# A change to a kernel

A Trainium2 kernel in raw Bass. Each change is traced through the code before it is run; then its result is given, and at the end why.

## The inputs

From the reference program:

~~~python
D_MODEL = 1024
BATCH = 1
SEQ = 256
DEPTH = 1
SSM_WIDTH = D_MODEL // 2
SSM_GROUP = 16
SSM_GROUPS = SSM_WIDTH // SSM_GROUP
SSM_STATE = 64
DT_MIN = 1e-3
DT_MAX = 1e-1
ATTN_HEADS = 8
HEAD_DIM = 64
ATTN_WIDTH = ATTN_HEADS * HEAD_DIM
MOBA_BLOCK = 256
MOBA_TOPK = 3
Q_CHUNK = 64
ROPE_THETA = 500000.0
ROT_DIM = HEAD_DIM // 4
IN_WIDTH = SSM_WIDTH + 3 * ATTN_WIDTH + 2 * D_MODEL
N_EXPERTS = 32
TOP_K = 4
D_FF = D_MODEL
SWIGLU_LIMIT = 7.0
SWIGLU_ALPHA = 1.702
EXPERT_ROWS = 256
RMS_EPS = 1e-5
kernel_name = 'hybrid_s5_moba_moe_block'
_drawn_inputs = setup_inputs
def setup_inputs(seed: int = 0) -> dict:
    key = jax.random.key(seed)
    ks = jax.random.split(key, 32)
    f32 = jnp.float32
    L, D, G, P, C = DEPTH, D_MODEL, SSM_GROUPS, SSM_STATE, SSM_GROUP
    def nrm(k, shape, scale):
        return jax.random.normal(k, shape, f32) * scale
    u01 = jax.random.uniform(ks[8], (L, G), f32)
    return {
        'x': nrm(ks[0], (BATCH, SEQ, D), 1.0),
        'c': nrm(ks[1], (BATCH, D), 1.0),
        'w_ada': nrm(ks[2], (L, D, 6 * D), D ** -0.5),
        'b_ada': nrm(ks[3], (L, 6 * D), 0.01),
        'g_mix': 1.0 + nrm(ks[4], (L, D), 0.01),
        'w_in': nrm(ks[5], (L, D, IN_WIDTH), D ** -0.5),
        'ssm_a_re': -0.5 + nrm(ks[6], (L, G, P), 0.01),
        'ssm_a_im': math.pi * jnp.arange(P, dtype=f32) + nrm(ks[7], (L, G, P), 0.01),
        'ssm_log_dt': math.log(DT_MIN) + u01 * (math.log(DT_MAX) - math.log(DT_MIN)),
        'ssm_b_re': nrm(ks[9], (L, G, P, C), (2 * C) ** -0.5),
        'ssm_b_im': nrm(ks[10], (L, G, P, C), (2 * C) ** -0.5),
        'ssm_c_re': nrm(ks[11], (L, G, C, P), (2 * P) ** -0.5),
        'ssm_c_im': nrm(ks[12], (L, G, C, P), (2 * P) ** -0.5),
        'ssm_d': nrm(ks[13], (L, SSM_WIDTH), 1.0),
        'w_glu': nrm(ks[14], (L, SSM_WIDTH, 2 * D), SSM_WIDTH ** -0.5),
        'w_attn_o': nrm(ks[15], (L, ATTN_WIDTH, D), ATTN_WIDTH ** -0.5),
        'w_out': nrm(ks[16], (L, D, D), D ** -0.5),
        'g_ffn': 1.0 + nrm(ks[17], (L, D), 0.01),
        'w_router': nrm(ks[18], (L, D, N_EXPERTS), D ** -0.5),
        'b_router': nrm(ks[19], (L, N_EXPERTS), 0.01),
        'w_gu': nrm(ks[20], (L, N_EXPERTS, D, 2 * D_FF), D ** -0.5),
        'b_gu': nrm(ks[21], (L, N_EXPERTS, 2 * D_FF), 0.01),
        'w_down': nrm(ks[22], (L, N_EXPERTS, D_FF, D), D_FF ** -0.5),
        'b_down': nrm(ks[23], (L, N_EXPERTS, D), 0.01),
        'g_final': 1.0 + nrm(ks[24], (D,), 0.01),
    }
def setup_inputs(seed=0):
    import zlib
    import numpy as np
    out = dict(_drawn_inputs(seed))
    spreads = {}
    factors = {'g_mix': 6.193,
     'ssm_a_re': 64.0,
     'ssm_log_dt': 20.947,
     'ssm_b_re': 22.472,
     'ssm_b_im': 32.195,
     'ssm_c_re': 25.152,
     'ssm_c_im': 22.018,
     'b_gu': 40.565,
     'b_down': 56.534,
     'g_final': 33.396,
     'ssm_a_im': 5.989,
     'g_ffn': 6.719,
     'b_router': 6.316}
    for name, (base, spread) in spreads.items():
        noise = np.random.default_rng([zlib.crc32(name.encode()), seed]).standard_normal(out[name].shape)
        drawn = base * np.exp(spread * noise) if base else spread * noise
        out[name] = jnp.asarray(drawn.astype(out[name].dtype))
    for name, factor in factors.items():
        out[name] = (out[name] * factor).astype(out[name].dtype)
    return out
~~~

## The kernel

This version passes the check below. Parts that the changes do not touch are left out, as marked.

~~~python
from contextlib import ExitStack
import numpy as np
import concourse.bass as bass
from concourse import mybir
F32 = mybir.dt.float32
I32 = mybir.dt.int32
ALU = mybir.AluOpType
ACT = mybir.ActivationFunctionType
AX = mybir.AxisListType
P = 128
D = 1024
T = 256
TT = T // P
KD = D // P
W = D // 2
KW = W // P
HEADS, HD = 8, 64
# ... lines 18 to 37 left out
R_C, R_GMIX, R_D, R_ADA, R_WIDE, R_GFFN, R_ALL = 0, 8, 16, 20, 36, 68, 76
RUN = 4
# ... lines 40 to 60 left out
def head_layout(c, g_mix, ssm_d, b_ada, g_ffn, a_re, a_im, log_dt):
# ... lines 62 to 64 left out
    for at, v in ((R_C, c[0]), (R_GMIX, g_mix[0]), (R_D, ssm_d[0]), (R_ADA, b_ada[0, 0:2 * D])):
        cols[:, at:at + v.shape[0] // P] = v.reshape(-1, P).T
    wide = np.concatenate([b_ada[0, 2 * D:6 * D], g_ffn[0]]).reshape(-1, P, RUN)
    cols[:, R_WIDE:R_ALL] = wide.transpose(1, 0, 2).reshape(P, -1)
    for j, v in enumerate((a_re[0], a_im[0], np.repeat(log_dt[0], N))):
        head[:, H_SSM + ST * j:H_SSM + ST * j + ST] = v.reshape(ST, P).T
    return head
def first_layout(w_ada):
    w = w_ada[0, :, 0:2 * D].reshape(2, 4, P, 2, 4, T)
    return np.ascontiguousarray(w.transpose(4, 0, 2, 1, 3, 5).reshape(KD, P, SLOT))
def pair_layout(w_in):
    w = w_in[0, :, 0:2 * W].reshape(4, 2, P, 2 * W)
    return np.ascontiguousarray(w.transpose(0, 2, 1, 3).reshape(4, P, SLOT))
def b_layout(b_re, b_im):
    out = np.zeros((4, 2, C, 2, KW, 2, N), np.float32)
    for r, w in enumerate((b_re, b_im)):
# ... lines 81 to 84 left out
def gate_layout(b_ada):
    out = np.zeros((P, D + W), np.float32)
    out[:, 0:D] = b_ada[0, 2 * D:3 * D]
    for h in range(2):
        out[CAP * h:CAP * h + CAP, D:] = b_ada[0, 5 * D + W * h:5 * D + W * h + W]
    return out
def c_layout(c_re, c_im):
    out = np.zeros((2, N, 2, KW, 4, 2, C), np.float32)
    for r, w in enumerate((c_re, c_im)):
# ... lines 94 to 97 left out
def build(nc, x, w_ada, w_in, w_glu, w_attn_o, w_out, w_router, b_router, w_gu, b_gu, w_down, b_down, g_final,
# ... lines 99 to 105 left out
    x_tok = sb("x_tok", [P, TT, D])
    xn_tok = sb("xn_tok", [P, TT, D])
    hT = sb("hT", [P, KD, T])
    cst = sb("cst", [P, C_BIAS + D])
# ... lines 110 to 115 left out
    stat = sb("stat", [P, 4, TT])
# ... lines 117 to 131 left out
    v_tok = cut(TT * W).rearrange("p (i n) -> p i n", i=TT)
    BT = cut(2 * KW * P).rearrange("p (r m n) -> p r m n", r=2, m=KW)
    CT = cut(2 * KW * P).rearrange("p (r m n) -> p r m n", r=2, m=KW)
    xs = cut(4 * 512).rearrange("p (b r n) -> p b r n", b=2, r=2)
    uT = cut(KW * T).rearrange("p (m t) -> p m t", m=KW)
    gaT = xn_tok[:, :, :].rearrange("p i d -> p (i d)").rearrange("p (m t) -> p m t", m=KD)
# ... lines 138 to 140 left out
    gate_mix, gate_ffn = gates[:, 0:D], gates[:, D:D + D // 2]
# ... lines 142 to 147 left out
    mergedT = esin.rearrange("p s t -> p (s t)")[:, 0:2048].rearrange("p (m t) -> p m t", m=KD)
    ybT = esin.rearrange("p s t -> p (s t)")[:, 2048:4096].rearrange("p (m t) -> p m t", m=KD)
    probs = sb("probs", [P, 6 * P])
    prob = probs[:, :].rearrange("p (h n) -> p h n", h=2)
    probT = gbT.rearrange("p m t -> p (m t)")[:, 1024:1024 + 6 * P].rearrange("p (h n) -> p h n", h=2)
    mx = sb("mx", [P, 2, 8])
    identb, maskb = (condb[:, :, :].rearrange("p k n -> p (k n)").bitcast(BF16)[:, P * j:P * j + P] for j in range(2))
    def xT_bank(k):
        return ps[:, (4, 7)[k % 2], 0:T]
    def x2T_bank(i, k):
        b, n = ((0, k) if k < 4 else (1, k - 4)) if i == 0 else ((4, k) if k < 4 else (1 - k // 6, k % 2))
        return ps[:, b, P * n:P * n + P]
    def wide_order(ap):
        return ap.rearrange("p (a n b) -> p a b n", b=RUN, n=P)
    def down_pair(ap, g):
        return ap.rearrange("p (n q) -> p q n", q=4)[:, 2 * g:2 * g + 2, :]
    def rows_of(ap):
        return ap.rearrange("p (q n) -> p q n", q=2)
    def odd_last(ap):
        return ap.rearrange("p (m b) -> p b m", b=RUN)
    def halves(ap):
        return ap.rearrange("p (b m) -> p b m", b=RUN)
    def stored(k):
        return slice(P * (2 * (k % RUN) + k // RUN), P * (2 * (k % RUN) + k // RUN) + P)
    work = gbT.rearrange("p m t -> p (m t)")[:, 0:10 * ST].rearrange("p (j s) -> p j s", s=ST)
    sprm = sb("sprm", [P, 5, ST])
    def state(j):
        return sprm[:, j, :] if j < 5 else work[:, j - 5, :]
    wide = 2048
    phases_at, mixer_at = (zone[:, 4 * wide * j:4 * wide * j + 4 * wide] for j in range(2))
    merged_at = phases_at[:, 2 * wide:3 * wide]
    xpart = zone[:, 16384:19456].bitcast(BF16).rearrange("p (c i d) -> p c i d", c=3, i=TT)
    hg = gates[:, 1536:2048].rearrange("p (f s) -> p f s", f=KD)
    modrow = gates[:, 1536:2048]
    ada_sum = {1: merged_at, 2: hT.rearrange("p k t -> p (k t)")}
    late = hT.rearrange("p k t -> p (k t)")
    gate, up = (late[:, 512 * j:512 * j + 512] for j in range(2))
    squares = tmp.rearrange("p r n -> p (r n)")
# ... lines 186 to 192 left out
    gfin_row = [a[32 * h:32 * h + 1, :] for h in range(2) for a in (xn_tok[:, 1, 3 * T:4 * T], condb[:, :, :].rearrange("p k n -> p (k n)"))]
    early_rows = [gate_mix, xn_tok[:, 0, :], late[:, D:2 * D]]
    poswt, pickwT = xn_tok[:, 1, 0:2 * T], xn_tok[:, 1, 2 * T:3 * T]
    brow = cst[:, C_BIAS:C_BIAS + D]
# ... lines 197 to 210 left out
    ps = ctx.enter_context(nc.psum_tensor("ps", [P, 8, 512], F32))
# ... lines 212 to 219 left out
    names = """x_in const_in head_in late_in gfin_in out_stored ones_set cond_set sprm_sb c_set gates_in phases modrow_sb modT_up mod1_sb sq1 xn1 xT_up
        hD_sb hA_sb proj_sb bu_up scanned xs_set xs_read rotated turned_up turned_sb sc_up negmax expd probs
        probsT_up probsT_sb o_up o_sb mod2_sb row_up row_sb y_skip gelu sig_ga sig_gb sigb_set ya_set
        yb_used merged out_up x1 sq2 xn2 x2T_up h2_sb logit_up top_set ex_set sel_set pos_up pos_sb pos_half rT_up
# ... lines 224 to 226 left out
        x_split scale1_set turn turned row_max sqsum2 lnD lnA lnP
        cond_half u_up biased_scale ada_used mask_set phase_hi scale2_set hgl_up hgl_sb sums_set""".split()
    S = {n: sem(n) for n in names}
    def linker(eng, s):
        count = [0]
        def link(ins):
            count[0] += 1
            ins.then_inc(s, 1)
            eng.wait_ge(s, count[0])
        return link
    def square(eng, link, n, own):
        a, b = ecos[:, own, n // 2:n // 2 + 1], esin[:, own, n // 2:n // 2 + 1]
        c1, s1 = ecos[:, own, n + 1:n + 2], esin[:, own, n + 1:n + 2]
        link(eng.tensor_tensor(c1, a, a, ALU.mult))
        link(eng.tensor_tensor(s1, b, b, ALU.mult))
        link(eng.tensor_tensor(ecos[:, own, n:n + 1], c1, s1, ALU.subtract))
        link(eng.tensor_tensor(c1, a, b, ALU.mult))
        link(eng.tensor_tensor(esin[:, own, n:n + 1], c1, c1, ALU.add))
    def double(eng, link, n, own, scratch):
        w = min(ST // 2, 512 // n)
        for s in range(own.start, own.stop, w):
# ... lines 248 to 258 left out
    def first_phase(eng, link, own):
        link(eng.memset(ecos[:, own, 0:1], 1.0))
        link(eng.memset(esin[:, own, 0:1], 0.0))
        link(eng.tensor_copy(ecos[:, own, 1:2], sprm[:, 1, own].unsqueeze(2)))
        link(eng.tensor_copy(esin[:, own, 1:2], sprm[:, 2, own].unsqueeze(2)))
# ... lines 264 to 271 left out
    place = {o: n for n, o in enumerate(order)}
# ... lines 273 to 276 left out
    done = {o: n + 1 for n, o in enumerate(use_order)}
    USED = len(use_order)
    def source(kind, n):
# ... lines 280 to 283 left out
        if kind == "ada":
            return ada[:, n % KD:n % KD + 1, 2 * D * (1 + n // KD):2 * D * (2 + n // KD)]
        if kind == "in":
            return win[:, 4 * (n % 2):4 * (n % 2) + 4, W * (n // 2):W * (n // 2) + W]
        if kind == "ao":
            return wao[:, :, W * n:W * n + W]
        if kind == "glu":
            j = (0, 2, 1, 3)[n]
            return glu[:, :, W * j:W * j + W]
# ... lines 293 to 312 left out
    def gu_slot(par, j):
        return gu_slots[2 * par + j // 2].rearrange("p (k n) -> p k n", k=RUN)[:, 2 * (j % 2):2 * (j % 2) + 2, :]
# ... lines 315 to 318 left out
    with nc.Block() as block:
        @block.sync
        def _(sp):
            sp.dma_start(head[:, :], head_in[:, :]).then_inc(S["head_in"], 16)
            sp.dma_start(x_tok[:, :, :], x[0].rearrange("(i p) d -> p i d", p=P)).then_inc(S["x_in"], 16)
# ... lines 324 to 335 left out
            def gu_rows(e):
                return w_gu[0, bass.ds(e, 1)].rearrange("e (a p b) n -> p (e a) b n", p=P, b=RUN)
            def dn_rows(e):
                return w_down[0, bass.ds(e, 1)].rearrange("e (h p q) n -> p (e h) q n", h=2, p=P)
            def load_gu(e, par, a):
                sp.dma_start(gu_slots[2 * par + a].rearrange("p (k n) -> p k n", k=RUN), gu_rows(e)[:, a]).then_inc(gu_in[GU_PIECES * par + 2 * a], 16)
# ... lines 342 to 367 left out
            sp.dma_start(gates[:, 0:D + W], gate_laid[:, :]).then_inc(S["gates_in"], 16)
            half_gu(0, 1, 0), half_gu(0, 1, 1)
            for n in range(place["ada", 8], place["out", 0]):
                load_piece(n)
            sp.wait_ge(w_used, done["ao", 1])
            half_gu(0, 0, 1)
            for n in range(place["out", 0], PRE):
                load_piece(n)
            for j in range(4):
                wait_free(PRE + j)
                half_gu(0, 2 + j // 2, j % 2)
            for j in range(4):
                wait_free(PRE + 4 + j)
                half_dn(j // 2, j % 2)
            sp.wait_ge(S["merged"], 2)
            half_gu(1, 0, 0), half_gu(1, 0, 1), half_gu(1, 1, 1)
            for j in range(4):
# ... lines 385 to 391 stand in the diff
                    sp.wait_ge(S["logit_up"], 4)
                sp.dma_start(early_rows[b], dn_rows(EARLY)[:, 1, 1 + b]).then_inc(early_dn_in, 16)
            def next_gu(i, e, par, part=(0, 1)):
                for a in part:
                    sp.wait_ge(w_used, i * PASS + (USED - 2 * PASS + 2 * a + 2))
                    load_gu(e, par, a)
            def next_dn(i, e, part=range(DN_PIECES)):
                for j in part:
                    sp.wait_ge(w_used, i * PASS + (USED - PASS + GU_PIECES + j + 1))
                    load_dn(e, j)
            def next_fine_gu(e, par, part=range(GU_PIECES)):
                for j in part:
                    sp.wait_ge(w_used, e * PASS + (USED - 2 * PASS + j + 1))
                    fine_gu(e, par, j)
            for e in range(1, FINE):
# ... lines 407 to 453 left out
            for i, h in ((0, 0), (0, 1), (1, 0)):
                own = slice(W * h, W * h + W)
                sp.wait_ge(S["fin_out"], 2 * i + h + 1)
                sp.dma_start(out[0, P * i:P * i + P, own], x_tok[:, i, own]).then_inc(S["out_stored"], 16)
            sp.wait_ge(S["out_stored"], 32 * TT)
        @block.tensor
        def _(pe):
# ... lines 461 to 471 left out
            def first_products(a):
# ... lines 473 to 476 left out
                for kk in range(4):
                    k = 4 * k4 + kk
                    for j in range(4):
                        last = mm(ps[32 * j:32 * j + 32, 5 + quarter % 2, 0:P], condb[:, k, :], w[:, kk, P * j:P * j + P],
# ... lines 481 to 485 left out
            def x_columns(quarter):
# ... lines 487 to 491 left out
                for k in (2 * quarter, 2 * quarter + 1):
                    for i in range(TT):
                        last = nc.tensor.transpose(xT_bank(k)[:, P * i:P * i + P], xn_tok[:, i, P * k:P * k + P], ident)
                last.then_inc(S["xT_up"], 1)
            def pair(g, k):
# ... lines 497 to 505 left out
                else:
                    for i in range(TT):
                        last = mm(ps[:, b + i, :], hT[:, k, P * i:P * i + P], w[:, k % 2, W:2 * W], start=(k == 0), stop=(k == KD - 1))
# ... lines 509 to 515 left out
            def proj(g, h, part=(0, 1, 2, 3), ms=(0, 1, 2, 3)):
# ... lines 517 to 519 left out
                if h == 0 and part[0] == 0:
# ... lines 521 to 530 left out
                for kk in part:
                    k = 4 * h + kk
                    if g <= 3:
                        for i in range(ms[0] // 2, ms[-1] // 2 + 1):
                            last = mm(ps[:, b + i, :], hT[:, k, P * i:P * i + P], w[:, kk, :], start=(k == 0), stop=(k == KD - 1))
                    else:
                        for m in ms:
                            last = mm(ps[:, b + m // 2, (m % 2) * T:(m % 2) * T + T], w[:, kk, P * m:P * m + P], hT[:, k, :],
                                      start=(k == 0 and m % 2 == 0), stop=(k == KD - 1), skip_group_check=True)
                if part[-1] == 3 and ms[-1] == 3:
# ... lines 541 to 567 left out
            def turned_columns(n):
                pe.wait_ge(S["proj_sb"], 2 + n)
                pe.wait_ge(S["rotated"], n + 1)
                for m in range(KW):
                    for i in range(TT):
                        c0 = (m % 2) * T + P * i
                        last = nc.tensor.transpose(ps[:, TURN_BANK[n] + m // 2, c0:c0 + P], (q_tok, k_tok)[n][:, i, P * m:P * m + P], ident)
                last.then_inc(S["turned_up"], 1)
            HEAD_BANK = (2, 3)
            def scores(p):
# ... lines 578 to 583 left out
                for c0, t0, s1 in ((0, 0, P), (P, P, T)):
                    for h in range(2):
                        a = HD * h
                        mm(ps[:, HEAD_BANK[h], c0:c0 + s1], qT[a:a + HD, p, t0:t0 + P], kT[a:a + HD, p, 0:s1], start=(c0 == 0), stop=False,
                           skip_group_check=True)
                for h in range(2):
                    for c0 in (0, 2 * P):
                        last = mm(ps[:, HEAD_BANK[h], c0:c0 + P], identb, maskb, start=False, stop=True, skip_group_check=True)
# ... lines 592 to 641 left out
            def modulation_products(n):
                if n == 1:
                    pe.wait_ge(S["row_sb"], 1)
                pe.wait_ge(S["ada_used"], KD * n)
                pe.wait_ge(S["ones_set"], 1)
                for j in range(2):
                    own = 512 * (2 * (2 - n) + j)
                    last = mm(ps[32 * j:32 * j + 32, MOD_BANK[n], :], ones[:, 0:32], ada_sum[n][:, own:own + 512],
                              start=True, stop=True, skip_group_check=True)
                last.then_inc(S["row_up"], 1)
            def modulation_columns(n):
                pe.wait_ge(S["modrow_sb"], 4 + n)
                for cb in range(4):
                    last = nc.tensor.transpose(ps[:, MOD_BANK[n], CAP * cb:CAP * cb + CAP],
                                               modrow[0:CAP].rearrange("p (n b) -> p b n", b=RUN)[:, cb, :], ident[0:CAP, 0:CAP])
                last.then_inc(S["modT_up"], 1)
            def gate_products(n):
                pe.wait_ge(S["ada_used"], KD * n)
                pe.wait_ge(S["ones_set"], 1)
                for h in range(2):
                    if n == 1:
                        last = mm(ps[:, 6 + h, :], ones[:, :], ada_sum[1][:, 512 * h:512 * h + 512], start=True, stop=True, skip_group_check=True)
                    else:
                        last = mm(ps[CAP * h:CAP * h + CAP, 7, :], ones[:, 0:CAP], ada_sum[2][:, D + 512 * h:D + 512 * h + 512],
                                  start=True, stop=True, skip_group_check=True)
                last.then_inc(S["row_up"], 1)
            for n in range(2):
# ... lines 669 to 673 left out
                for kk in range(KW):
                    pe.wait_ge(S["o_sb"], kk + 1)
                    for m in range(4):
                        last = mm(ps[:, 2 * n + m // 2, (m % 2) * T:(m % 2) * T + T], w[:, kk, P * m:P * m + P], oT[:, kk, :],
                                  start=(kk == 0 and m % 2 == 0), stop=(kk == KW - 1), skip_group_check=True)
# ... lines 679 to 682 left out
            for n, b in enumerate((4, 6, 0, 2)):
# ... lines 684 to 690 left out
                for kk in range(KW):
                    for m in range(4):
                        last = mm(ps[:, b + m // 2, (m % 2) * T:(m % 2) * T + T], w[:, kk, P * m:P * m + P], gluT[:, kk, :],
                                  start=(kk == 0 and m % 2 == 0), stop=(kk == KW - 1), skip_group_check=True)
                    if n == 0 and kk == 1:
                        modulation_products(1)
                    if n == 0 and kk == 2:
                        modulation_columns(1)
                last.then_inc(w_used, 1)
            def fill(n):
                mm(ps[:, 7, 0:n], ident, cst[:, 0:n], start=True, stop=True, skip_group_check=True)
            def gate_up_biases():
                for h in range(2):
                    for b in range(2):
                        own = slice(EXPERTS * b, EXPERTS * b + EXPERTS)
                        mm(ps[CAP * h:CAP * h + CAP, b, :], hotb[own, :], brow[own, 512 * h:512 * h + 512],
                           start=True, stop=False, skip_group_check=True)
            def router_columns(i, ks):
                for k in ks:
                    last = nc.tensor.transpose(x2T_bank(i, k), wide_order(x_tok[:, i, :])[:, k // RUN, k % RUN, :], ident)
                last.then_inc(S["x2T_up"], 1)
            def router(i, ks):
                for k in ks:
                    for h in range(2):
                        a = P * i + CAP * h
                        last = mm(ps[CAP * h:CAP * h + CAP, 5 + i, 0:EXPERTS], hT[:, k, a:a + CAP], wr2[:, k, :],
                                  start=(k == 0), stop=(k == KD - 1), skip_group_check=True)
                if ks[-1] == KD - 1:
                    last.then_inc(S["logit_up"], 1)
# ... lines 720 to 736 left out
            for n in range(4):
                w = slot(take("out", n), 2)
                if n == 0:
                    pe.wait_ge(S["ya_set"], 1)
                pe.wait_ge(S["merged"], 1 if n < 2 else 2)
                if n == 2:
                    modulation_products(2)
                    gate_products(2)
                    router_shift()
                if n == 3:
                    modulation_columns(2)
                for kk in range(2):
                    k = 2 * n + kk
                    for h in range(2):
                        last = mm(ps[:, 4 + h, :], mergedT[:, k, 0:P], w[:, kk, 512 * h:512 * h + 512],
                                  start=(k == 0), stop=(k == KD - 1))
# ... lines 753 to 800 stand in the diff
            pe.wait_ge(S["sel_set"], TT)
            position_sums(tri, 1, 1, False, True).then_inc(S["pos_up"], 1)
            fill(384)
            pe.wait_ge(S["sq2"], 3)
            pe.wait_ge(S["pick_set"], 1)
            for f in range(KD):
                last = mm(ps[:, 2 + f // 4, CAP * (f % 4):CAP * (f % 4) + CAP], xn_tok[:, 1, stored(f)], pick32,
                          start=False, stop=True, skip_group_check=True)
                if f % 4 == 3:
                    last.then_inc(S["hgl_up" if f == 3 else "hg_up"], 1)
            def expert_counts():
                for i in range(TT):
                    for a in range(0, P, EXPERTS):
                        last = mm(ps[a:a + EXPERTS, 6, 0:1], sel[:, i, :], ones[:, 0:1],
                                  start=(i == 0), stop=(i == TT - 1), skip_group_check=True)
                last.then_inc(S["pos_up"], 1)
# ... lines 817 to 823 left out
            def further_items():
                own = slice(3 * EXPERTS, P)
                pe.wait_ge(S["pos_sb"], 2)
                for j, src in enumerate((rt[:, 1], rt[:, 2])):
                    for i in range(TT):
                        last = mm(ps[own, 3, T * j + P * i:T * j + P * i + P], src[:, i, :], ident, start=True, stop=True,
# ... lines 830 to 837 left out
            def item_table():
                own = slice(3 * EXPERTS, P)
                pe.wait_ge(S["hot_set"], 1)
                for i in range(TT):
                    for a in (0, CAP):
                        t = P * i + a
                        mm(ps[a:a + CAP, 4, 16 * i:16 * i + OVER], rowT[:, 0, t:t + CAP], hot[own, 0, EXPERTS:ITEMS], start=True, stop=False,
                           skip_group_check=True)
                        mm(ps[a:a + CAP, 4, 16 * i:16 * i + OVER], ones[own, 0:CAP], hot[own, 1, EXPERTS:ITEMS], start=False, stop=True,
                           skip_group_check=True)
                mm(ps[:, 4, 2 * CAP:2 * CAP + OVER], ones[own, :], hot[own, 1, EXPERTS:ITEMS], start=True, stop=True, skip_group_check=True)
# ... lines 849 to 867 left out
            def spread_final():
                pe.wait_ge(S["gfin_in"], 64)
                for r in range(4):
                    own = slice(32 * (r // 2), 32 * (r // 2) + 1)
                    mm(gfin[r // 2][:, T * (r % 2):T * (r % 2) + T], ones[own, :], gfin_row[r], start=True, stop=True, skip_group_check=True)
            def item(i, par, turn, first=False, last_expert=False, odd=FINE_GU, early=False):
# ... lines 874 to 879 left out
                for j in range(GU_PIECES):
# ... lines 881 to 888 left out
                    for kk in range(2):
                        if last_expert and j == GU_PIECES - 1 and kk == 1:
                            pe.wait_ge(last_gu_in, 16)
                        for b in range(2):
                            for h in range(2):
                                last = mm(ps[CAP * h:CAP * h + CAP, b, :], hg[:, 2 * j + kk, :],
                                          w[:, kk, D * b + 512 * h:D * b + 512 * h + 512],
                                          start=False, stop=(j == GU_PIECES - 1 and kk == 1), skip_group_check=True)
# ... lines 897 to 912 left out
                own = slice(2 * EXPERTS, 3 * EXPERTS)
                for h in range(2):
                    last = mm(ps[CAP * h:CAP * h + CAP, 3, :], hotb[own, :], brow[own, 512 * h:512 * h + 512],
# ... lines 916 to 971 left out
        def _(act):
            link = linker(act, S["lnA"])
            act.wait_ge(S["lnD"], 1)
            link(nc.scalar.activation(stat[:, 1, :], stat[:, 3, :], ACT.Exp))
            act.wait_ge(S["head_in"], 16)
            nc.scalar.activation(cond[:, :], cols[:, R_C:R_C + KD], ACT.Exp, scale=-1.0).then_inc(S["cond_half"], 1)
# ... lines 978 to 982 left out
            nc.scalar.activation(state(7), state(6), ACT.Sin, scale=0.5).then_inc(S["curve_set"], 1)
            act.wait_ge(S["x_in"], 16)
            for i in range(TT):
                link(nc.scalar.activation(hT[:, 4 * i:4 * i + 4, :].rearrange("p k t -> p (k t)"), x_tok[:, i, :], ACT.Square,
                                          accum_out=stat[:, 0, i:i + 1]))
            nc.scalar.activation(stat[:, 1, :], stat[:, 0, :], ACT.Sqrt, bias=stat[:, 3, 0:1], scale=1.0 / D).then_inc(S["sq1"], 1)
# ... lines 989 to 991 left out
            def first_hidden(quarter):
# ... lines 993 to 996 left out
                nc.scalar.activation(hT[:, k, :], xT_bank(k), ACT.Identity,
                                     bias=mod[:, SH1 + k:SH1 + k + 1], scale=scale1[:, k:k + 1]).then_inc(S["hA_sb"], 1)
            def first_modulated(quarter):
# ... lines 1000 to 1002 left out
                for j in range(2):
                    k = 2 * quarter + j
                    nc.scalar.activation(mod[:, SH1 + k:SH1 + k + 1], up[:, j], ACT.Identity,
                                         bias=cols[:, R_ADA + k:R_ADA + k + 1])
                    last = nc.scalar.activation(scale1[:, k:k + 1], up[:, 2 + j], ACT.Identity,
                                                bias=mod[:, SC1 + k:SC1 + k + 1], scale=cols[:, R_GMIX + k:R_GMIX + k + 1])
# ... lines 1009 to 1011 left out
                for j in range(2):
                    k = 2 * quarter + j
                    nc.scalar.activation(hT[:, k, :], xT_bank(k), ACT.Identity, bias=mod[:, SH1 + k:SH1 + k + 1],
                                         scale=scale1[:, k:k + 1]).then_inc(S["hA_sb" if j else "hD_sb"], 1)
# ... lines 1016 to 1031 left out
            def head_pair(p):
                act.wait_ge(S["negmax"], p + 1)
                for h in range(2):
                    for j, (a, b) in enumerate(((0, P), (P, 3 * P))):
                        c = 2 * j + h
                        nc.scalar.activation(prob[:, h, a:b], ps[:, 2 + h, a:b], ACT.Exp, bias=mx[:, p % 2, c:c + 1],
                                             scale=HD ** -0.5, accum_out=mx[:, p % 2, 4 + c:5 + c]).then_inc(S["expd"], 1)
                act.wait_ge(S["sums_set"], p + 1)
                for h in range(2):
                    for j, (a, b) in enumerate(((0, P), (P, 3 * P))):
                        c = 4 + 2 * j + h
                        nc.scalar.activation(prob[:, h, a:b], prob[:, h, a:b], ACT.Copy, scale=mx[:, p % 2, c:c + 1]).then_inc(S["probs"], 1)
# ... lines 1044 to 1054 left out
            for p, dst in enumerate((gaT[:, 0:4, :], gaT[:, 4:8, :], gbT[:, 0:4, :])):
# ... lines 1056 to 1061 left out
            act.dma_start(wr.rearrange("p (a b) e -> p a (b e)", b=RUN), w_router[0].rearrange("(a p b) e -> p a (b e)", p=P, b=RUN)).then_inc(S["late_in"], 16)
            act.dma_start(brt[:, :], b_router.to_broadcast([P, EXPERTS])).then_inc(S["late_in"], 16)
            for j in range(2):
                act.dma_start(brow[EXPERTS * j:EXPERTS * j + EXPERTS, :], b_gu[0, :, D * j:D * j + D]).then_inc(S["late_in"], 16)
# ... lines 1066 to 1084 left out
            sigmoid_b(1)
            row_copy(2)
            act.wait_ge(S["x1"], 1)
            nc.scalar.activation(squares, x_tok[:, 0, :], ACT.Square, accum_out=stat[:, 0, 0:1]).then_inc(S["sqsum2"], 1)
            act.wait_ge(S["sqsum2"], 1)
            nc.scalar.activation(stat[:, 1, 0:1], stat[:, 0, 0:1], ACT.Sqrt, bias=stat[:, 3, 0:1], scale=1.0 / D).then_inc(S["sq2"], 1)
            act.wait_ge(S["x2T_up"], 1)
            nc.scalar.copy(hT[:, 0:4, 0:P], ps[:, 0, :].rearrange("p (k t) -> p k t", k=4)).then_inc(S["h2_sb"], 1)
            act.wait_ge(S["rstd_set"], 1)
            nc.scalar.activation(halves(xpart[:, 0, 0]), odd_last(x_tok[:, 0, :]), ACT.Copy, scale=stat[:, 2, 0:1]).then_inc(S["xh_set"], 1)
            act.wait_ge(S["xr_set"], 1)
            nc.scalar.copy(xpart[:, 1, 0], xn_tok[:, 0, :]).then_inc(S["xm_set"], 1)
            act.wait_ge(S["x1"], 2)
            nc.scalar.activation(squares[:, 0:512], x_tok[:, 1, 0:512], ACT.Square, accum_out=mx[:, 0, 0:1]).then_inc(S["sqsum2"], 1)
            act.wait_ge(S["sqsum2"], 2)
            nc.scalar.activation(mx[:, 0, 2:3], mx[:, 0, 0:1], ACT.Identity, bias=stat[:, 3, 0:1], scale=1.0 / D).then_inc(S["sqsum2"], 1)
# ... lines 1101 to 1111 stand in the diff
            nc.scalar.copy(xpart[:, 0, 1], xn_tok[:, 1, :]).then_inc(S["xh_set"], 1)
            for i in range(TT):
                act.wait_ge(S["top_set"], i + 1)
                nc.scalar.activation(rt[:, 3, i, :], lg[:, i, :], ACT.Exp, bias=rs[:, i, 0:1]).then_inc(S["ex_set"], 1)
            act.wait_ge(S["xr_set"], 2)
            nc.scalar.copy(xpart[:, 1, 1], xn_tok[:, 1, :]).then_inc(S["xm_set"], 1)
            act.wait_ge(S["rT_up"], 1)
            nc.scalar.copy(brow[3 * EXPERTS:P, 0:2 * T], ps[3 * EXPERTS:P, 3, :]).then_inc(S["rT_sb"], 1)
            act.wait_ge(S["x_split"], TT)
            for r in range(4):
                act.dma_start(gfin_row[r], g_final[T * r:T * r + T].rearrange("(a d) -> a d", a=1)).then_inc(S["gfin_in"], 16)
            def item(i, first=False):
                for g in range(2):
                    pair = slice(2 * P * g, 2 * P * g + 2 * P)
                    act.wait_ge(S["gated"], i * 2 + (g + 1))
                    nc.scalar.activation(sig[:, pair], gate[:, pair], ACT.Sigmoid, scale=ALPHA).then_inc(S["sig_set"], 1)
# ... lines 1128 to 1133 left out
                    act.wait_ge(S["x_split"], TT)
                else:
                    act.wait_ge(S["pwT_set"], i)
                nc.scalar.copy(poswt, ps[:, 5, :]).then_inc(S["pw_sb"], 1)
            item(0, first=True)
            with act.Fori(1, EXPERTS) as i:
                item(i)
            act.wait_ge(S["item_sb"], 5)
            count = act.value_load(icnt[0:1, 0:1], min_val=EXPERTS, max_val=ITEMS)
            with act.If(count > EXPERTS):
                with act.Fori(EXPERTS, ITEMS) as i:
                    with act.If(i < count):
                        item(i)
            nc.scalar.activation(stat[:, 1, :], stat[:, 3, :], ACT.Sqrt).then_inc(S["sq3"], 1)
            act.wait_ge(S["sq3"], 1)
# ... lines 1149 to 1155 stand in the diff
            act.wait_ge(last_out, 1)
            act.dma_start(out[0, P:T, W:D], x_tok[:, 1, W:D]).then_inc(S["out_stored"], 16)
        @block.gpsimd
        def _(pool):
            nc.gpsimd.memset(ones[:, :], 1.0).then_inc(S["ones_set"], 1)
            link = linker(pool, S["lnP"])
            pool.wait_ge(S["sprm_sb"], 1)
            first_phase(nc.gpsimd, link, HIGH)
            for n in (2, 4, 8, 16, 32):
                square(nc.gpsimd, link, n, HIGH)
                double(nc.gpsimd, link, n, HIGH, (xs[:, 0, 0], xs[:, 0, 1]))
            square(nc.gpsimd, link, T // 4, HIGH)
            double(nc.gpsimd, link, T // 4, HIGH, (xs[:, 0, 0], xs[:, 0, 1]))
            square(nc.gpsimd, link, T // 2, HIGH)
            pool.wait_ge(S["phases"], 1)
# ... lines 1171 to 1193 left out
        def _(dve):
            link = linker(dve, S["lnD"])
            V = nc.vector
            link(V.memset(stat[:, 3, :], EPS))
# ... lines 1198 to 1208 left out
            def modT(bank):
                return ps[:, bank, 0:4 * CAP].rearrange("p (c j r) -> p c j r", c=4, j=2)[:, :, :, 0]
# ... lines 1211 to 1223 left out
            for part in parts + [rest]:
                link(V.scalar_tensor_tensor(state(6), state(8), -float(part), state(6), ALU.mult, ALU.add))
# ... lines 1226 to 1234 left out
            def normalized():
                dve.wait_ge(S["sq1"], 1)
                link(V.reciprocal(stat[:, 2, :], stat[:, 1, :]))
                for i in range(TT):
                    V.tensor_scalar(xn_tok[:, i, :], x_tok[:, i, :], stat[:, 2, i:i + 1], None, ALU.mult).then_inc(S["xn1"], 1)
# ... lines 1240 to 1282 left out
            def weighted_c():
                cr, ci = (sprm[:, j, :].unsqueeze(2).to_broadcast([P, ST, 2 * C]) for j in (3, 4))
                c0, c1 = (CT[:, r].rearrange("p m (s c) -> p (m s) c", s=4) for r in range(2))
                t0, t1 = (tmp[:, r, :].rearrange("p (s c) -> p s c", s=ST) for r in range(2))
                link(V.tensor_tensor(t0, c1, ci, ALU.mult))
                link(V.tensor_tensor(t1, c0, ci, ALU.mult))
                link(V.tensor_tensor(c0, c0, cr, ALU.mult))
                link(V.tensor_tensor(c1, c1, cr, ALU.mult))
                V.tensor_tensor(c0, c0, t0, ALU.subtract).then_inc(S["c_set"], 1)
# ... lines 1292 to 1311 left out
            def recurrence(j):
# ... lines 1313 to 1330 left out
                for r, turned in enumerate((bi, br)):
# ... lines 1332 to 1337 left out
            def largest(p):
                b = p % 2
                dve.wait_ge(S["sc_up"], p + 1)
                V.tensor_reduce(mx[:, b, 0:2], ps[:, 2:4, 0:P], AX.X, ALU.max).then_inc(S["row_max"], 1)
                V.tensor_reduce(mx[:, b, 2:4], ps[:, 2:4, P:3 * P], AX.X, ALU.max).then_inc(S["row_max"], 1)
                dve.wait_ge(S["row_max"], 2 * p + 2)
                V.tensor_scalar(mx[:, b, 0:4], mx[:, b, 0:4], -HD ** -0.5, None, ALU.mult).then_inc(S["negmax"], 1)
            def inverse_sums(p):
                b = p % 2
                dve.wait_ge(S["expd"], 4 * p + 4)
                V.reciprocal(mx[:, b, 4:8], mx[:, b, 4:8]).then_inc(S["sums_set"], 1)
# ... lines 1349 to 1390 left out
            def merge(h):
# ... lines 1392 to 1400 left out
                link(V.tensor_tensor(mergedT[:, m4, :], yaT[:, m4, :], gaT[:, m4, :], ALU.mult))
                V.tensor_tensor(mergedT[:, m4, :], mergedT[:, m4, :], ybT[:, m4, :], ALU.add).then_inc(S["merged"], 1)
# ... lines 1403 to 1409 left out
            V.tensor_tensor(gate_mix, ps[:, 6:8, :].rearrange("p b n -> p (b n)"), gate_mix, ALU.add).then_inc(S["row_sb"], 1)
            ada_part(8), ada_part(9)
            modulation(1)
            for a in range(10, 13):
                ada_part(a)
            merge(0)
            for a in range(13, 16):
                ada_part(a)
            merge(1)
            dve.wait_ge(S["logit_up"], 1)
            V.tensor_tensor(shift_row, ps[0:1, 3, 0:EXPERTS], brt[0:1, :], ALU.add).then_inc(shift_set, 1)
            modulation(2)
            dve.wait_ge(S["late_in"], 80)
            V.tensor_tensor(wr2, wr, scale2[:, :].unsqueeze(2).to_broadcast([P, KD, EXPERTS]), ALU.mult).then_inc(S["xn2"], 1)
            V.tensor_copy(hot[:, 0, 0:EXPERTS], cst[:, C_ID32:C_ID32 + EXPERTS]).then_inc(S["pos_sb"], 1)
            dve.wait_ge(S["pos_sb"], 1)
            def add_rows_of(i, n, width, banks):
                part = slice(n, n + width)
                scr = xn_tok[:, i, part]
                link(V.tensor_tensor(scr, banks, gate_mix[:, part], ALU.mult))
                V.tensor_tensor(x_tok[:, i, part], x_tok[:, i, part], scr, ALU.add).then_inc(S["x1"], 1)
            def inverse(i):
                dve.wait_ge(S["sq2"], i + 1)
                V.reciprocal(stat[:, 2, i:i + 1], stat[:, 1, i:i + 1]).then_inc(S["rstd_set"], 1)
                dve.wait_ge(S["rstd_set"], i + 1)
            sel, pos, wgt, ex, eq, run = (rt[:, j] for j in range(6))
            def chosen(i):
                dve.wait_ge(S["logit_up"], i + 3)
                link(V.scalar_tensor_tensor(lg[:, i, :], ps[:, 5 + i, 0:EXPERTS], stat[:, 2, i:i + 1], brt[:, :], ALU.mult, ALU.add))
                link(V.max(top[:, i, :], lg[:, i, :]))
                t4 = top[:, i, TOPK - 1:TOPK]
                link(V.tensor_scalar(sel[:, i, :], lg[:, i, :], t4, None, ALU.is_gt))
                link(V.tensor_reduce(rs[:, i, 1:2], sel[:, i, :], AX.X, ALU.add))
                link(V.tensor_scalar(rs[:, i, 1:2], rs[:, i, 1:2], -1.0, float(TOPK), ALU.mult, ALU.add))
                link(V.tensor_scalar(eq[:, i, :], lg[:, i, :], t4, None, ALU.is_equal))
                link(V.tensor_tensor_scan(run[:, i, :], ones[:, 0:EXPERTS], eq[:, i, :], 0.0, ALU.mult, ALU.add))
                link(V.scalar_tensor_tensor(eq[:, i, :], run[:, i, :], rs[:, i, 1:2], eq[:, i, :], ALU.is_le, ALU.mult))
                V.tensor_tensor(sel[:, i, :], sel[:, i, :], eq[:, i, :], ALU.add).then_inc(S["sel_set"], 1)
                dve.wait_ge(S["sel_set"], i + 1)
# ... lines 1449 to 1458 left out
            V.tensor_tensor(gate_ffn, ps[:, 7, :], gate_ffn, ALU.add).then_inc(S["row_sb"], 1)
            dve.wait_ge(S["row_sb"], 1)
            dve.wait_ge(S["out_up"], 1)
            add_rows_of(0, 0, D, ps[:, 4:6, :].rearrange("p b n -> p (b n)"))
            dve.wait_ge(S["logit_up"], 2)
            link(V.tensor_copy(brt[:, :], ps[:, 3, 2 * EXPERTS:3 * EXPERTS]))
            dve.wait_ge(S["x2T_up"], 1)
            V.tensor_copy(hT[:, 4:8, 0:P], ps[:, 1, :].rearrange("p (k t) -> p k t", k=4)).then_inc(S["xn2"], 1)
            inverse(0)
            dve.wait_ge(S["ones_set"], 1)
            chosen(0)
            dve.wait_ge(S["out_up"], 2)
            add_rows_of(1, 0, 512, ps[:, 6, :])
            dve.wait_ge(S["xh_set"], 1)
            V.scalar_tensor_tensor(halves(xn_tok[:, 0, :]), odd_last(x_tok[:, 0, :]), stat[:, 2, 0:1], halves(xpart[:, 0, 0]),
# ... lines 1474 to 1484 stand in the diff
            counted(1)
            V.tensor_scalar(pick32, slots, posI[:, 1, 0:1], None, ALU.is_equal).then_inc(S["pick_set"], 1)
            for i in range(TT):
                V.tensor_scalar(rs[:, i, 0:1], top[:, i, 0:1], -1.0, None, ALU.mult).then_inc(S["top_set"], 1)
            link(V.tensor_copy(pos, posI[:, :, 0:EXPERTS]))
            def first_modulated(half):
                f4 = slice(4 * half, 4 * half + 4)
                dve.wait_ge(S["hg_up" if half else "hgl_up"], 1)
                V.tensor_tensor(hg[:, f4, :], ps[:, 2 + half, 0:T].rearrange("p (f s) -> p f s", f=4),
                                scale2[:, f4].unsqueeze(2).to_broadcast([P, 4, CAP]), ALU.mult).then_inc(S["hg_half" if half else "turn"], 1)
                if half:
                    dve.wait_ge(S["hg_half"], 1)
                else:
                    dve.wait_ge(S["turn"], 4 * 2 * KW + 1)
                V.tensor_tensor(hg[:, f4, :], hg[:, f4, :], mod[:, SH2 + 4 * half:SH2 + 4 * half + 4].unsqueeze(2).to_broadcast([P, 4, CAP]),
# ... lines 1500 to 1503 left out
            V.tensor_tensor(xn_tok[:, 1, :], xn_tok[:, 1, :], xpart[:, 0, 1], ALU.subtract).then_inc(S["xr_set"], 1)
# ... lines 1505 to 1518 left out
            V.tensor_tensor(xpart[:, 2, 1], xn_tok[:, 1, :], xpart[:, 1, 1], ALU.subtract).then_inc(S["x_split"], 1)
# ... lines 1520 to 1548 left out
            def add_rows(i, t, bank=6):
                for h in range(2):
                    dve.wait_ge(S["comb_up"], i * 4 + (2 * t + h + 1))
                    V.tensor_tensor(x_tok[:, t, 512 * h:512 * h + 512], x_tok[:, t, 512 * h:512 * h + 512], ps[:, bank + h, :],
# ... lines 1553 to 1588 left out
            dve.wait_ge(S["row_sb"], 2)
# ... lines 1590 to 1603 left out
            V.tensor_tensor(ysb, x_tok[:, 1, W:D], gfin[1], ALU.mult).then_inc(last_scaled, 1)
            dve.wait_ge(S["sq3"], 2)
            link(V.reciprocal(stat[:, 2, 0:1], stat[:, 1, 0:1]))
            for h in range(2):
                own = slice(W * h, W * h + W)
                V.scalar_tensor_tensor(x_tok[:, 0, own], x_tok[:, 0, own], stat[:, 2, 0:1], gfin[h], ALU.mult, ALU.mult).then_inc(S["fin_out"], 1)
            dve.wait_ge(S["sq3"], 3)
            V.reciprocal(stat[:, 2, 1:2], stat[:, 1, 1:2]).then_inc(last_scaled, 1)
            dve.wait_ge(last_scaled, 2)
            V.scalar_tensor_tensor(x_tok[:, 1, 0:W], x_tok[:, 1, 0:W], stat[:, 2, 1:2], gfin[0], ALU.mult, ALU.mult).then_inc(S["fin_out"], 1)
    ctx.close()
_INS = ["x", "w_ada", "w_in", "w_glu", "w_attn_o", "w_out", "w_router", "b_router", "w_gu", "b_gu", "w_down", "b_down", "g_final"]
def kernel(**inputs):
# ... lines 1617 to 1628 left out
    out = nc.dram_tensor("out_0", (1, T, D), F32, kind="ExternalOutput").ap()
# ... lines 1630 to 1632 left out
~~~

## The check

Each version is built for the chip and then run in the instruction-level simulator with its race detector on. The run must end, and the outputs must be finite and agree with the reference within bounds. A version can fail by a data race, a semaphore race, a deadlock, NaN or inf, wrong values, a read of memory that it has not written, or a refusal by the build. The simulator fills memory that was never written with NaN and refuses most reads of bytes that still belong to an earlier tile.

## Change 1, to the kernel above

~~~diff
--- before.py
+++ after.py
@@ -385,7 +385,7 @@
                 wait_free(PRE + 8 + j)
                 half_gu(1, 2 + j // 2, j % 2)
             half_gu(1, 1, 0)
-            sp.wait_ge(S["x1"], 3)
+            sp.wait_ge(S["x1"], 4)
             sp.wait_ge(S["x_split"], 1)
             for b in range(3):
                 if b == 2:
@@ -753,48 +753,52 @@
             last.then_inc(S["out_up"], 1)
             pe.wait_ge(S["row_sb"], 1)
             router_shift_rows()
-            for h in range(2):
+            for part, (c0, width, bank) in enumerate(((0, 512, 6), (512, 256, 7), (768, 256, 6))):
+                if part == 1:
+                    pe.wait_ge(S["row_sb"], 2)
+                if part == 2:
+                    pe.wait_ge(S["x1"], 2)
                 for n in range(4):
-                    if (h, n) == (0, 2):
+                    if (part, n) == (0, 2):
                         pe.wait_ge(S["x1"], 1)
                         pe.wait_ge(S["ya_set"], 2)
                         router_columns(0, range(KD))
-                    if (h, n) == (1, 0):
-                        pe.wait_ge(S["row_sb"], 2)
+                    if (part, n) == (1, 0):
                         pe.wait_ge(S["h2_sb"], 1)
                         pe.wait_ge(S["xn2"], 2)
                         router(0, range(KD))
-                    if (h, n) == (1, 2):
+                    if (part, n) == (2, 0):
                         pe.wait_ge(S["ones_set"], 1)
                         pe.wait_ge(S["sel_set"], 1)
                         position_sums(tri, 0, 0, True, True)
                         position_sums(ones, 0, 1, True, False).then_inc(S["pos_up"], 1)
-                    if (h, n) == (1, 3):
-                        pe.wait_ge(S["x1"], 2)
+                    if (part, n) == (2, 2):
                         router_columns(1, range(4))
                     w = slot(place["out", n], 2)
                     for kk in range(2):
                         k = 2 * n + kk
-                        last = mm(ps[:, 6 + h, :], mergedT[:, k, P:T], w[:, kk, 512 * h:512 * h + 512],
+                        last = mm(ps[:, bank, 0:width], mergedT[:, k, P:T], w[:, kk, c0:c0 + width],
                                   start=(k == 0), stop=(k == KD - 1))
-                    if h == 1:
+                    if part == 2:
                         last.then_inc(w_used, 1)
-                if h == 0:
+                if part < 2:
                     last.then_inc(S["out_up"], 1)
+            pe.wait_ge(S["x1"], 3)
+            router_columns(1, (4, 5))
             pe.wait_ge(S["pick_half"], 1)
             pe.wait_ge(S["x_split"], 1)
             for f in range(KD):
                 for c in range(3):
                     mm(ps[:, 2 + f // 4, CAP * (f % 4):CAP * (f % 4) + CAP], xpart[:, c, 0, stored(f)], pick[:, 0, :],
                        start=(f % 4 == 0 and c == 0), stop=False, skip_group_check=True)
+            pe.wait_ge(S["x1"], 4)
+            router_columns(1, (6, 7))
             pe.wait_ge(S["h2_sb"], 2)
             router(1, range(4))
-            pe.wait_ge(S["x1"], 3)
-            router_columns(1, range(4, KD))
-            fill(384)
             pe.wait_ge(S["h2_sb"], 3)
+            router(1, (4, 5))
             pe.wait_ge(S["xn2"], 3)
-            router(1, range(4, KD))
+            router(1, (6, 7))
             pe.wait_ge(S["hotb_set"], 1)
             gate_up_biases()
             fill(384), fill(384)
@@ -1101,11 +1105,15 @@
             act.wait_ge(S["x2T_up"], 2)
             nc.scalar.copy(hT[:, 0:4, P:T], ps[:, 4, :].rearrange("p (k t) -> p k t", k=4)).then_inc(S["h2_sb"], 1)
             act.wait_ge(S["x1"], 3)
-            nc.scalar.activation(squares[:, 512:1024], x_tok[:, 1, 512:1024], ACT.Square, accum_out=mx[:, 0, 1:2]).then_inc(S["sqsum2"], 1)
+            nc.scalar.activation(squares[:, 512:768], x_tok[:, 1, 512:768], ACT.Square, accum_out=mx[:, 0, 1:2]).then_inc(S["sqsum2"], 1)
+            act.wait_ge(S["sqsum2"], 4)
+            nc.scalar.activation(mx[:, 0, 3:4], mx[:, 0, 1:2], ACT.Identity, bias=mx[:, 0, 2:3], scale=1.0 / D).then_inc(S["sqsum2"], 1)
             act.wait_ge(S["x2T_up"], 3)
             nc.scalar.copy(hT[:, 4:6, P:T], ps[:, 1, 0:T].rearrange("p (k t) -> p k t", k=2)).then_inc(S["h2_sb"], 1)
-            act.wait_ge(S["sqsum2"], 4)
-            nc.scalar.activation(stat[:, 1, 1:2], mx[:, 0, 1:2], ACT.Sqrt, bias=mx[:, 0, 2:3], scale=1.0 / D).then_inc(S["sq2"], 1)
+            act.wait_ge(S["x1"], 4)
+            nc.scalar.activation(squares[:, 768:1024], x_tok[:, 1, 768:1024], ACT.Square, accum_out=mx[:, 0, 4:5]).then_inc(S["sqsum2"], 1)
+            act.wait_ge(S["sqsum2"], 6)
+            nc.scalar.activation(stat[:, 1, 1:2], mx[:, 0, 4:5], ACT.Sqrt, bias=mx[:, 0, 3:4], scale=1.0 / D).then_inc(S["sq2"], 1)
             act.wait_ge(S["rstd_set"], 2)
             nc.scalar.activation(halves(xn_tok[:, 1, :]), odd_last(x_tok[:, 1, :]), ACT.Copy, scale=stat[:, 2, 1:2]).then_inc(S["sq2"], 1)
             act.wait_ge(S["sq2"], 3)
@@ -1149,7 +1157,7 @@
             for i in range(TT):
                 act.wait_ge(S["comb_add"], count * 4 + (2 * i + 2))
                 nc.scalar.activation(late[:, D * i:D * i + D], x_tok[:, i, :], ACT.Square, accum_out=mx[:, i, 0:1]).then_inc(S["sqsum2"], 1)
-                act.wait_ge(S["sqsum2"], 4 + i + 1)
+                act.wait_ge(S["sqsum2"], 6 + i + 1)
                 nc.scalar.activation(stat[:, 1, i:i + 1], mx[:, i, 0:1], ACT.Sqrt, bias=stat[:, 3, 0:1], scale=1.0 / D).then_inc(S["sq3"], 1)
             act.wait_ge(last_scaled, 2)
             nc.scalar.activation(x_tok[:, 1, W:D], ysb, ACT.Copy, scale=stat[:, 2, 1:2]).then_inc(last_out, 1)
@@ -1474,11 +1482,13 @@
                                    ALU.mult, ALU.subtract).then_inc(S["xr_set"], 1)
             counted(0)
             V.tensor_scalar(pick[:, 0, :], slots, posI[:, 0, 0:1], None, ALU.is_equal).then_inc(S["pick_half"], 1)
+            dve.wait_ge(S["out_up"], 3)
+            add_rows_of(1, 512, 256, ps[:, 7, 0:256])
             dve.wait_ge(S["xm_set"], 1)
             V.tensor_tensor(xpart[:, 2, 0], xn_tok[:, 0, :], xpart[:, 1, 0], ALU.subtract).then_inc(S["x_split"], 1)
             dve.wait_ge(w_used, USED)
-            add_rows_of(1, 512, 512, ps[:, 7, :])
-            dve.wait_ge(S["x2T_up"], 3)
+            add_rows_of(1, 768, 256, ps[:, 6, 0:256])
+            dve.wait_ge(S["x2T_up"], 4)
             V.tensor_copy(hT[:, 6:8, P:T], ps[:, 0, 0:T].rearrange("p (k t) -> p k t", k=2)).then_inc(S["xn2"], 1)
             inverse(1)
             chosen(1)
~~~

### Trace

1. Hunks in diff order.
   - Sync queue: the wait before the `early_rows` loads goes from `x1` 3 to 4.
   - PE, second token tile of the output projection: two 512-column passes become three, (0,512, bank 6), (512,256, bank 7), (768,256, bank 6). `out_up` gains a third increment. Position sums and `router_columns` move. `router_columns(1, range(4, KD))` splits into (4,5) after `x1` 3 and (6,7) after `x1` 4. `router(1, range(4, KD))` splits likewise.
   - ACT: the second square covers 512:768, an Identity writes `mx[:, 0, 3:4]`, and a third square over 768:1024 writes `mx[:, 0, 4:5]`. `sqsum2` gains two increments, and the late waits rise from 4 to 6.
   - DVE: `add_rows_of` is called for 512:768 from bank 7 after `out_up` 3, then for 768:1024 from bank 6 after `w_used` USED. The `x2T_up` wait becomes 4.

2. `x1` counts. `add_rows_of(0, 0, D, ...)` gives 1, `(1, 0, 512)` gives 2, `(1, 512, 256)` gives 3 and `(1, 768, 256)` gives 4. The sync wait for 4 protects `gate_mix`, which is `early_rows[0]` and is read until the last add. The old 3 was the last count and the new 4 is the last count.

3. Do the waits form a cycle? PE part 0 gives `out_up` 2 and part 1 gives `out_up` 3 once `row_sb` 2, `h2_sb` 1 and `xn2` 2 hold. DVE reaches `out_up` 2 and posts `x1` 2, which releases part 2. Part 2 at n=0 needs `sel_set` 1, posted earlier by `chosen(0)`, and posts `pos_up` for `counted(0)`. DVE then meets `out_up` 3, already posted, and gives `x1` 3. Part 2 posts `w_used` for n=0..3, reaching USED, so the last add can run. No cycle appears in the printed lines.

4. Bank reuse. Bank 7 is read by the `gate_ffn` add, and part 1 starts after `row_sb` 2. Part 1 writes columns 0:256 of it, and DVE reads exactly `ps[:, 7, 0:256]`. Bank 6 part 0 is read under `x1` 2; part 2 opens with `pe.wait_ge(S["x1"], 2)` before its `start=True`. `router(1, ...)` writes `ps[..., 6, 0:EXPERTS]`, which now overlaps the part 2 result. It comes after `pe.wait_ge(S["x1"], 4)`, and `x1` 4 follows the DVE read of bank 6 through its link. `fill(384)` on bank 7 is later than that as well. These reuses are ordered.

5. Where do the position sums land? That body is left out. In the passing code they ran inside the bank 7 accumulation and before the wait for the bank 6 read, so neither bank fits: by the Trainium skill's PSUM page a `first_mm` clears the written bits over the whole bank in the quadrants written. No conflict with parts in banks 6 and 7 can be read from the printed lines.

6. `sqsum2` counts: tile 0 square 1, first half square 2, Identity 3, 512:768 square 4, new Identity 5, third square 6. The new Identity waits for 4, so `mx[:, 0, 1:2]` and `mx[:, 0, 2:3]` are complete. The Sqrt waits for 6, so columns 3 and 4 are complete. `mx` has 8 columns. The final loop posts 7 and 8, and its waits are `6 + i + 1` = 7 and 8. The sum is (s0/D + eps) + s1/D + s2/D, unchanged in meaning.

7. `x2T_up`: `router_columns(0)` 1, (1, range(4)) 2, (4,5) 3, (6,7) 4. For i=1, `x2T_bank` gives k=4,5 bank 1 (n=0,1) and k=6,7 bank 0 (n=0,1). ACT copies bank 1 after 3; DVE copies bank 0 after 4. Old contents of banks 0 and 1 were drained under `h2_sb` 1 and `xn2` 2. `router(1, (4, 5))` follows `h2_sb` 3 and `(6, 7)` follows `xn2` 3. `logit_up` is posted only when `ks[-1]` is 7, so its total stays.

8. What does each transpose read from `x_tok`? The source is `wide_order(x_tok[:, i, :])[:, k // RUN, k % RUN, :]`, with `wide_order` rearranging "p (a n b) -> p a b n", b=4, n=128. Column = 512a + 4n + b.
   - k=0: a=0, b=0, columns 0, 4, ..., 508. For k in 0..3 all columns lie in 0:512, covered by `x1` 2.
   - k=4: a=1, b=0, columns 512, 516, ..., 1020.
   - k=5: a=1, b=1, columns 513, 517, ..., 1021.
   
   So k=4 is not the contiguous 128-column block 512:640. Of its 128 columns, n=64..127 fall in 768:1024.

9. Which wait covers those? PE executes `pe.wait_ge(S["x1"], 3)` and then `router_columns(1, (4, 5))`. `x1` 3 is posted by `add_rows_of(1, 512, 256, ...)`, which wrote only columns 512:768. Columns 768:1024 are written by `V.tensor_tensor(x_tok[:, i, part], x_tok[:, i, part], scr, ALU.add)` with part 768:1024, and that posts `x1` 4. PE waits for 4 only after the (4,5) transposes and the pick matmuls.

10. Could another edge order the pair? DVE's last add waits for `w_used` USED, posted by the final part 2 matmul, which PE issues before the (4,5) transposes. It does not wait for `x2T_up` 3 first; its `x2T_up` 4 wait comes after the add. In the other direction PE has no wait on `x1` 4 before the read. PE read and DVE write of `x_tok[:, 1, 768:1024]` are therefore unordered both ways. The architecture page of the Trainium skill says engines run in parallel and meet only through semaphores.

11. Consequence beyond the race: if PE reads early, half of the contraction values for k=4,5 lack the mixer branch in 128 tokens, so the router logits would be wrong. The ACT squares do not share the fault: 512:768 is read under `x1` 3 and 768:1024 under `x1` 4, both contiguous.

12. Weighing. Waits, counts, banks and the mean-square split hold. The one fault is the strided transposes released by `x1` 3. The missing order is a property of the program, present on every schedule, so the race detector should report it before any output comparison, where stale values would only be a later symptom. The forecast is a data race on `x_tok` between TensorE and VectorE.

Verdict before the run: it fails with a data race (chance of passing: 3 in 100).

### Result

The version failed with a data race.

~~~text
RaceCondition: Single-core race (core 0)
WRITE(x_tok) without proper synchronization with prior op READ(x_tok) which is PE instruction #719, but this WRITE is only synchronized with PE instructions through #718.
Prior Instruction I-1575 :  PE Matmult wait:S[x1]>=3 out=[dt.float32@ps_set+512:[[4096, 128], [1, 128]]] in=[dt.float32@head_set:[[256, 128], [1, 128]], dt.float32@x_tok_set+1536:[[2048, 128], [4, 128]]] start_tensor_calc=True stop_tensor_calc=True is_transpose=True tile_size=(128, 128) tile_position=(0, 0) 
Current Instruction I-4887 : DVE TensorTensor wait:S[lnD]>=142 out=[dt.float32@x_tok_set+1792:[[2048, 128], [1, 256]]] in=[dt.float32@x_tok_set+1792:[[2048, 128], [1, 256]], dt.float32@xn_tok_set+1792:[[2048, 128], [1, 256]]] op=AluOpType.add  update:S[x1]++1
~~~

## Trying a fix

Steps 8 to 10 already found this. The READ wait `S[x1]>=3` and source `x_tok_set+1536` with `[4, 128]` are the k=4 transpose of token tile 1; the WRITE at `x_tok_set+1792`, 256 wide, is the add that posts `x1` 4, synchronized only through PE #718.

~~~diff
--- before.py
+++ after.py
@@ -784,6 +784,4 @@
                 if part < 2:
                     last.then_inc(S["out_up"], 1)
-            pe.wait_ge(S["x1"], 3)
-            router_columns(1, (4, 5))
             pe.wait_ge(S["pick_half"], 1)
             pe.wait_ge(S["x_split"], 1)
@@ -793,4 +791,5 @@
                        start=(f % 4 == 0 and c == 0), stop=False, skip_group_check=True)
             pe.wait_ge(S["x1"], 4)
+            router_columns(1, (4, 5))
             router_columns(1, (6, 7))
             pe.wait_ge(S["h2_sb"], 2)
~~~

Both transpose pairs now follow `x1` 4, so all of 512:1024 is written before any is read. `x2T_up` still ends at 4, in the same order. The last add needs `w_used` USED and ACT's `xm_set`, neither of which depends on the moved transposes, so no cycle appears. The three parts and split squares stay. The remaining risk is a second fault in left-out lines, such as the position sums' bank or other uses of `mx`. Chance of passing: 88 in 100.

The patched version passed the check.

The pass confirms the cure for this schedule of waits; the patched version was not run on a chip. The wait for `x1` 4 is needed, since k = 4 and 5 each span both adds. Given up is the early start of those transposes, now behind the pick matmuls. The forecast's "all of 512:1024 is written before any is read" holds for the transposes only: ACT squares 512:768 under `x1` 3, safely.

## Why change 1 failed

A semaphore count covers only the columns written before it is posted, so a transpose that needs the new values must be ordered after the writes of every column of its strided pattern, here by a wait for `x1` 4. The rule comes from the code's index arithmetic. Before the change, `x1` 3 followed the whole 512:1024 add. The Trainium skill's architecture page calls unsynced concurrent access a real hazard. On a chip the transpose could take pre-add values into the router logits (not run).

The trace in hindsight. The forecast was right. Step 8 decided it by expanding `wide_order`, and steps 9 and 10 by matching each `x1` count to its add and finding no other edge; these three hold. Step 5 rested on the left-out body of the position sums; the patched version keeps their place in part 2, so its pass supports that reading in the simulator. The stale logits of step 11 were not run.

To carry over. When an add is split and a consumer is released by an earlier semaphore count, expand the consumer's access pattern to actual columns: a k index under a strided rearrange may span every piece of the split.
